# A change to a kernel

A Trainium2 kernel in Tile. Each change is traced through the code before it is run; then its result is given, and at the end why.

## The inputs

From the reference program:

~~~python
D_MODEL = 1024
BATCH = 1
SEQ = 256
DEPTH = 1
DEC_BATCH = 8
DEC_SEQ = 4
PAST_LEN = 1024
PAGE_SIZE = 128
D_PLE = 256
A_GROUPS = 4
A_WIDTH = 128
A_CHUNK = 128
A_DIM = A_GROUPS * A_WIDTH
B_HEADS = 8
B_HEAD_DIM = 64
B_DIM = B_HEADS * B_HEAD_DIM
MOBA_BLOCK = 256
MOBA_TOPK = 3
Q_BLOCK = 64
D_FF = 4 * D_MODEL
IN_DIM = 2 * A_DIM + 3 * B_DIM
EPS = 1e-6
kernel_name = "hymba_gmlp_moba_decode_step"
_drawn_inputs = setup_inputs
def setup_inputs(seed: int = 0) -> dict:
    key = jax.random.key(seed)
    ks = jax.random.split(key, 24)
    n_pages = PAST_LEN // PAGE_SIZE
    n_used = DEC_BATCH * n_pages
    n_pool = n_used + (n_used + 3) // 4
    f32 = jnp.float32
    nrm = lambda k, shp, sc: jax.random.normal(k, shp, f32) * sc
    gain = lambda k, shp: 1.0 + 0.05 * jax.random.normal(k, shp, f32)
    page_table = jax.random.permutation(ks[6], n_pool)[:n_used].reshape(DEC_BATCH, n_pages).astype(jnp.int32)
    return {
        "x_prompt": nrm(ks[0], (BATCH, SEQ, D_MODEL), 1.0),
        "x_sample": nrm(ks[1], (DEC_BATCH, DEC_SEQ, D_MODEL), 1.0),
        "p_prompt": nrm(ks[2], (DEPTH, BATCH, SEQ, D_PLE), 1.0),
        "p_sample": nrm(ks[3], (DEPTH, DEC_BATCH, DEC_SEQ, D_PLE), 1.0),
        "cache_k": nrm(ks[4], (DEPTH, n_pool, PAGE_SIZE, B_HEADS, B_HEAD_DIM), 1.0),
        "cache_v": nrm(ks[5], (DEPTH, n_pool, PAGE_SIZE, B_HEADS, B_HEAD_DIM), 1.0),
        "page_table": page_table,
        "ln1": gain(ks[7], (DEPTH, D_MODEL)),
        "w_in": nrm(ks[8], (DEPTH, D_MODEL, IN_DIM), D_MODEL ** -0.5),
        "a_v_norm": gain(ks[9], (DEPTH, A_GROUPS, A_WIDTH)),
        "a_ws": nrm(ks[10], (DEPTH, A_GROUPS, A_CHUNK, A_CHUNK), A_CHUNK ** -0.5),
        "a_bs": gain(ks[11], (DEPTH, A_GROUPS, A_CHUNK)),
        "q_norm": gain(ks[12], (DEPTH, B_HEAD_DIM)),
        "k_norm": gain(ks[13], (DEPTH, B_HEAD_DIM)),
        "w_out": nrm(ks[14], (DEPTH, A_DIM + B_DIM, D_MODEL), (A_DIM + B_DIM) ** -0.5),
        "ln2": gain(ks[15], (DEPTH, D_MODEL)),
        "w_up": nrm(ks[16], (DEPTH, D_MODEL, D_FF), D_MODEL ** -0.5),
        "w_down": nrm(ks[17], (DEPTH, D_FF, D_MODEL), D_FF ** -0.5),
        "ln3": gain(ks[18], (DEPTH, D_MODEL)),
        "w_ple_gate": nrm(ks[19], (DEPTH, D_MODEL, D_MODEL), D_MODEL ** -0.5),
        "w_ple_proj": nrm(ks[20], (DEPTH, D_PLE, D_MODEL), D_PLE ** -0.5),
        "ple_norm": gain(ks[21], (DEPTH, D_MODEL)),
    }
def setup_inputs(seed=0):
    import zlib
    import numpy as np
    out = dict(_drawn_inputs(seed))
    spreads = {}
    factors = {'a_bs': 2.705, 'q_norm': 8.0, 'ln3': 8.0, 'ple_norm': 3.587}
    for name, (base, spread) in spreads.items():
        noise = np.random.default_rng([zlib.crc32(name.encode()), seed]).standard_normal(out[name].shape)
        drawn = base * np.exp(spread * noise) if base else spread * noise
        out[name] = __import__('jax').numpy.asarray(drawn.astype(out[name].dtype))
    for name, factor in factors.items():
        out[name] = (out[name] * factor).astype(out[name].dtype)
    return out
~~~

## The kernel

This version passes the check below. Lines that stand in the diff are not repeated here, as marked.

~~~python
from contextlib import ExitStack
import concourse.bass as bass
import concourse.tile as tile
from concourse import mybir
from concourse._compat import with_exitstack
F32 = mybir.dt.float32
F32R = mybir.dt.float32r
I32 = mybir.dt.int32
AF = mybir.ActivationFunctionType
OP = mybir.AluOpType
AX = mybir.AxisListType
N = 288
NP = 256
NS = 32
D = 1024
EPS = 1e-6
SCALE = 0.125
NEG = -1e30
NRAW = 4
NHI = 3
# ... lines 21 to 29 stand in the diff
                     y_o, k_o, v_o, s_o):
    nc = tc.nc
    ctx.enter_context(tc.manual_schedule())
    pe, act, dve, pool, sp = nc.tensor, nc.scalar, nc.vector, nc.gpsimd, nc.sync
    sb = ctx.enter_context(tc.tile_pool(name="sb", bufs=1))
    ps = ctx.enter_context(tc.tile_pool(name="ps", bufs=1, space=bass.MemoryType.PSUM))
    uid = [0]
    def stile(shape, tag, bufs=1, dt=F32):
        uid[0] += 1
        return sb.tile(shape, dt, name=f"{tag}_{uid[0]}", tag=tag, bufs=bufs)
    def ptile(tag, bufs):
        uid[0] += 1
        return ps.tile([128, 512], F32, name=f"{tag}_{uid[0]}", tag=tag, bufs=bufs)
    def mm_ps():
        return ptile("mm", 3)
    def misc_ps():
        return ptile("misc", 3)
    def s_ps():
        return ptile("S", 2)
    def tmp():
        return stile([128, N], "tmp", 6)
    pt_sb = stile([1, 64], "pt", dt=I32)
    vec_sb = stile([128, 38], "vec")
    cst = stile([128, 604], "const")
    aws_sb = stile([128, 4, 128], "aws")
    abd_sb = stile([NS, 4, NS], "abd")
    abs_sb = stile([128, 4, 128], "abs")
    ones = stile([128, 128], "ones")
    eps = stile([128, 1], "eps")
    pool.dma_start(pt_sb, pt)
# ... lines 60 to 65 stand in the diff
    plen = lambda k: vec_sb[:, 24 + k:25 + k]
    avn = lambda k: vec_sb[:, 32 + k:33 + k]
    qng = vec_sb[:, 36:37]
    kng = vec_sb[:, 37:38]
    ident = cst[:, 0:128]
    cmask = cst[:, 128:256]
    blk = cst[:, 256:384]
    omask = cst[:, 384:448]
    hmask = cst[:, 448:456]
    sel = cst[:, 456:472]
    iota = cst[:, 472:476]
    tri = cst[:, 476:604]
    h = stile([128, 8, N], "h")
    e = stile([128, 8, N], "e")
    T1 = stile([128, 4 * N], "T1")
# ... lines 81 to 112 stand in the diff
        pe.matmul(out, lhsT=wl, rhs=xh, start=False, stop=stop)
    def split(dh, dl, src, scale=None):
        if scale is None:
            act.activation(dh, src, AF.Copy)
            dve.tensor_tensor(dl, src, dh.bitcast(F32), OP.subtract)
# ... lines 118 to 315 stand in the diff
            pp = slice(64 * hh, 64 * hh + 64)
            p = misc_ps()
            S.append(p)
            tp = (64 * hh, 0)
            pe.matmul(p[:, 0:128], lhsT=qn[pp, j, 0:128], rhs=kn[pp, j, 0:128], start=True, stop=False,
                      tile_position=tp)
            pe.matmul(p[:, 0:128], lhsT=ident, rhs=cmask, start=False, stop=True)
# ... lines 323 to 328 stand in the diff
        for hh in range(2):
            dve.tensor_reduce(mx[:, 2 * hh:2 * hh + 1], S[hh][:, 0:128], AX.X, OP.max)
            dve.tensor_reduce(mx[:, 2 * hh + 1:2 * hh + 2], S[hh][:, 256:512], AX.X, OP.max)
        dve.tensor_scalar(mx, mx, -SCALE, None, op0=OP.mult)
        for hh in range(2):
            act.activation(P[hh][:, 0:128], S[hh][:, 0:128], AF.Exp, bias=mx[:, 2 * hh:2 * hh + 1], scale=SCALE,
# ... lines 335 to 387 stand in the diff
        c0 = 256 * (n % 2)
        for j in range(4):
            for b in range(4):
                q0 = 256 * j + 128 * g + 32 * b
# ... lines 392 to 404 stand in the diff
        b5 = stile([128, 5], "b5", 2)
        dve.tensor_reduce(s1[:, 0:1], bs, AX.X, OP.min)
        dve.scalar_tensor_tensor(w4, bs, s1[:, 0:1], iota, OP.is_le, OP.mult)
        dve.tensor_reduce(s1[:, 1:2], w4, AX.X, OP.max)
        dve.tensor_scalar(b5[:, 0:4], w4, s1[:, 1:2], NEG, op0=OP.is_equal, op1=OP.mult)
        dve.memset(b5[:, 4:5], 0.0)
        dve.tensor_tensor(bm, bm, b5, OP.add)
        dve.tensor_reduce(s1[:, 2:3], bm, AX.X, OP.max)
        dve.tensor_scalar(b5, b5, s1[:, 2:3], SCALE, op0=OP.subtract, op1=OP.mult)
        sm = stile([128, 5], "sm", 2)
        for n in range(4):
# ... lines 416 to 442 stand in the diff
                pe.matmul(st["O"][32 * b:32 * b + 32, :], lhsT=PT[0:NS, 1024 + 32 * b:1056 + 32 * b], rhs=vn_s,
                          start=True, stop=False, tile_position=(0, 32 * b))
        O = st["O"]
        for j in range(2):
            for b in range(4):
                c = 128 * (2 * n + j) + 32 * b
# ... lines 449 to 484 stand in the diff
            act.activation(st["acc"], h[:, m], AF.Square)
# ... lines 486 to 526 stand in the diff
        hid += [t[:, 2 * N * i:2 * N * i + 2 * N] for i in range(7)]
    for nm in ("T5", "T6"):
# ... lines 529 to 589 stand in the diff
    i = np.arange(128)
    c[:, 0:128] = np.eye(128)
    c[:, 128:256] = np.where(i[None, :] <= i[:, None], 0.0, NEG)
    c[:, 256:384] = (i[:, None] // 64 == i[None, :] // 64)
    b4, q = i // 32, (i % 32) // 8
    for g in range(2):
        key = np.arange(32)
        ok = (key[None, :] // 4 == (4 * g + b4)[:, None]) & (key[None, :] % 4 <= q[:, None])
        c[:, 384 + 32 * g:416 + 32 * g] = np.where(ok, 0.0, NEG)
    c[:, 448:456] = (i[:, None] % 8 == np.arange(8)[None, :])
    c[:, 456:472] = (i[:, None] // 8 == np.arange(16)[None, :])
    c[:, 472:476] = np.arange(1, 5)[None, :]
    c[:, 476:604] = (i[:, None] <= i[None, :])
    return c
def kernel(x_prompt, x_sample, p_prompt, p_sample, cache_k, cache_v, page_table,
           ln1, w_in, a_v_norm, a_ws, a_bs, q_norm, k_norm, w_out,
           ln2, w_up, w_down, ln3, w_ple_gate, w_ple_proj, ple_norm):
    import numpy as np
    import concourse.bacc as _bacc
    from concourse.bass_utils import run_bass_kernel_spmd as _run
    A = lambda a: np.asarray(a)
    x = np.concatenate([A(x_prompt).reshape(NP, D), A(x_sample).reshape(NS, D)])
    p = np.concatenate([A(p_prompt).reshape(NP, 256), A(p_sample).reshape(NS, 256)])
    feat = lambda a: a.T.reshape(-1, 128, N).transpose(1, 0, 2)
    def chunks(m, kt, nf):
        a = A(m)
        a = a.reshape(a.shape[0] // (128 * kt), kt, 128, a.shape[1] // nf, nf)
        return a.transpose(3, 0, 2, 1, 4).reshape(-1, 128, 1024)
    wi = A(w_in)[0]
    cols = [wi[:, s:s + 512] for s in (1024, 1536, 2048, 512, 0)]
    wo = A(w_out)[0]
    wall = np.concatenate(
        [chunks(A(w_ple_proj)[0], 2, 512)] + [chunks(c, 8, 128) for c in cols]
        + [chunks(wo[:512], 4, 256), chunks(wo[512:], 4, 256), chunks(A(w_up)[0], 8, 128),
           chunks(A(w_down)[0], 8, 128), chunks(A(w_ple_gate)[0], 8, 128)])
    kc = A(cache_k)[0].reshape(NPOOL, 128, 4, 2, 64).transpose(0, 3, 4, 2, 1).reshape(NPOOL, 128, 512)
    vc = A(cache_v)[0].reshape(NPOOL, 128, 512)
    c8 = lambda a: A(a).reshape(-1, 128).T
    vec = np.concatenate([c8(ln1), c8(ln2), c8(ln3), c8(ple_norm), A(a_v_norm)[0].T,
                          np.tile(A(q_norm)[0], 2)[:, None], np.tile(A(k_norm)[0], 2)[:, None]], axis=1)
    ws = A(a_ws)[0]
    aws = ws.transpose(2, 0, 1)
    abd = np.zeros((8, 4, 4, 8, 4), np.float32)
    for b in range(8):
        abd[b, :, :, b, :] = ws[:, :4, :4].transpose(2, 0, 1)
    ins = {
        "w": wall, "xT": feat(x), "pT": feat(p), "kT": kc, "vP": vc,
        "pt": A(page_table).reshape(1, 64), "vec": vec, "const": _constants(),
        "aws": aws, "abd": abd.reshape(NS, 4, NS), "abs": A(a_bs)[0],
    }
    ins = {k: np.ascontiguousarray(v) for k, v in ins.items()}
    outs = {"y_o": (128, 8, N), "k_o": (128, 4, N), "v_o": (128, 4, N), "s_o": (128, 4, NS)}
    nc = _bacc.Bacc("TRN2", target_bir_lowering=False, num_devices=1)
    args = [nc.dram_tensor(k, v.shape, mybir.dt.from_np(v.dtype), kind="ExternalInput").ap() for k, v in ins.items()]
    args += [nc.dram_tensor(k, s, F32, kind="ExternalOutput").ap() for k, s in outs.items()]
    with tile.TileContext(nc) as tc:
        tile_decode_step(tc, *args)
    r = _run(nc, [ins], core_ids=[0]).results[0]
    tok = lambda a: np.ascontiguousarray(np.asarray(a).transpose(2, 1, 0).reshape(a.shape[2], -1))
    y, k, v, s = (tok(r[n]) for n in outs)
    return (y[:NP].reshape(1, NP, D), y[NP:].reshape(8, 4, D),
            k[:NP].reshape(1, 1, NP, 8, 64), v[:NP].reshape(1, 1, NP, 8, 64),
            k[NP:].reshape(1, 8, 4, 8, 64), v[NP:].reshape(1, 8, 4, 8, 64),
            s.reshape(1, 8, 4, 4, 128))
~~~

## The check

Each version is built for the chip and then run in the instruction-level simulator with its race detector on. The run must end, and the outputs must be finite and agree with the reference within bounds. A version can fail by a data race, a semaphore race, a deadlock, NaN or inf, wrong values, a read of memory that it has not written, or a refusal by the build. The simulator fills memory that was never written with NaN and refuses most reads of bytes that still belong to an earlier tile. Tile gives a tile its slot at its first write; tiles of one tag take their slots in the order in which the code first writes them, while other ready work may be reordered; a deadlock over slots is found when the kernel is built. The race detector takes semaphore waits and drains, with what follows from them, as order. Queue order serves between TensorE's matmuls and transposes, except in the row-tile case below; on another engine it does not order a compute instruction's write after an earlier compute instruction's read, whatever the distance. It also counts as data races, when nothing orders them, two engines on one PSUM bank and 32-partition quadrant, reads included; two matmuls from different row tiles of one tiling mode into one bank and quadrant; and two Pool instructions in which different Q7 cores both read or both write the same 16 partitions, the cores being counted from each operand's start partition. A wait on an engine's compute instruction covers its earlier compute instructions. Most reads of SBUF or PSUM bytes last written under another tensor's name are refused, padding included.

## Change 1, to the kernel above

~~~diff
--- before.py
+++ after.py
@@ -21,9 +21,10 @@
 NKV = 4
 N_IN = 20
 NPOOL = 80
+POOL_PAGES = (1, 4, 7)
 ORDER = (
-    "w w w w w w w w w K w w w K w w w K w w w K w w V w w V G G V G G V "
-    "K A K A K A K A V V V o o V o o O O O O"
+    "p p q l q q l m q k l k K k k v K v v v K a a a K a u u V u u V G G V G G V "
+    "A K A K A K A K o o V V V V o o O O O O"
 ).split()
 @with_exitstack
 def tile_decode_step(ctx: ExitStack, tc: tile.TileContext, w, xT, pT, kT, vP, pt, vec, const, aws, abd, abs_,
@@ -60,6 +61,8 @@
     pool.dma_start(vec_sb, vec)
     dve.memset(ones, 1.0)
     dve.memset(eps, EPS)
+    heps = stile([128, 1], "heps")
+    dve.memset(heps, -0.5 * EPS)
     ln1 = lambda k: vec_sb[:, k:k + 1]
     ln2 = lambda k: vec_sb[:, 8 + k:9 + k]
     ln3 = lambda k: vec_sb[:, 16 + k:17 + k]
@@ -81,32 +84,79 @@
     Qbd = stile([128, 4 * N], "T6")
     pool.memset(Qbd, 0.0)
     Qb = Qbd[:, :1024].rearrange("p (j b q h) -> p j b q h", j=4, b=8, q=4, h=8)
+    NW = w.shape[0]
     raw, hi, lo = {}, {}, {}
-    def load_w(c):
-        if c >= w.shape[0]:
+    def load_w(c, parts=1):
+        if c >= NW:
             return
         raw[c] = stile([128, 1024], "raw", NRAW)
-        sp.dma_start(raw[c], w[c])
-    def split_w(c):
-        if c >= w.shape[0] or c in hi:
+        n = 1024 // parts
+        for i in range(parts):
+            sp.dma_start(raw[c][:, n * i:n * i + n], w[c][:, n * i:n * i + n])
+    def split_hi(c, a=0, b=1024):
+        if c >= NW:
             return
-        hi[c] = stile([128, 1024], "hi", NHI, F32R)
-        act.activation(hi[c], raw[c], AF.Copy)
-        lo[c] = stile([128, 1024], "lo", NHI, F32R)
-        dve.tensor_tensor(lo[c], raw[c], hi[c].bitcast(F32), OP.subtract)
+        if a == 0:
+            hi[c] = stile([128, 1024], "hi", NHI, F32R)
+        act.activation(hi[c][:, a:b], raw[c][:, a:b], AF.Copy)
+    def split_lo(c, a=0, b=1024):
+        if c >= NW:
+            return
+        if a == 0:
+            lo[c] = stile([128, 1024], "lo", NHI, F32R)
+        dve.tensor_tensor(lo[c][:, a:b], raw[c][:, a:b], hi[c][:, a:b].bitcast(F32), OP.subtract)
     kvt = {}
     def load_kv(t):
         if t >= 16:
             return
         kvt[t] = stile([128, 4096], "kv", NKV)
-        kind, g, n = (t // 4) % 2, t // 8, t % 4
+        g, kind, n = t // 8, (t // 4) % 2, t % 4
         for i in range(8):
             b4, j = i // 2, i % 2
-            eng = pool if i in (1, 4, 7) else sp
+            eng = pool if i in POOL_PAGES else sp
             idx = (4 * g + b4) * 8 + 2 * n + j
             page = eng.value_load(pt_sb[0:1, idx:idx + 1], min_val=0, max_val=NPOOL - 1)
             src = (vP if kind else kT)[bass.ds(page, 1)].rearrange("o p f -> p (o f)")
             eng.dma_start(kvt[t][:, 512 * i:512 * (i + 1)], src)
+    pending = []
+    def advance(entry):
+        r = next(entry[1], None)
+        if r is not None:
+            pending.append([r, entry[1]])
+    def start(gen):
+        advance([0, gen])
+    def due(first):
+        if first:
+            for q in pending:
+                q[0] -= 1
+        while True:
+            q = next((q for q in pending if (q[0] == 0)), None)
+            if q is None:
+                return
+            pending.remove(q)
+            r = next(q[1], None)
+            if r is not None:
+                pending.append([r if r else -0.5, q[1]])
+    def step(unit=None, weights=None):
+        if weights is not None:
+            split_hi(weights + 2)
+        for q in pending:
+            q[0] = 0 if q[0] == -0.5 else q[0]
+        due(True)
+        if unit is not None:
+            r = next(unit, None)
+            if r is not None:
+                pending.append([r, unit])
+        if weights is not None:
+            split_lo(weights + 2)
+            load_w(weights + 2 + NRAW)
+        for q in pending:
+            if q[0] == -0.5:
+                q[0] = 0
+        due(False)
+    def drain():
+        while pending:
+            step()
     def mm3(out, wh, wl, xh, xl, start, stop):
         pe.matmul(out, lhsT=wh, rhs=xh, start=start, stop=False)
         pe.matmul(out, lhsT=wh, rhs=xl, start=False, stop=False)
@@ -118,198 +168,193 @@
         else:
             act.activation(dh, src, AF.Copy, scale=scale)
             dve.scalar_tensor_tensor(dl, src, scale, dh.bitcast(F32), OP.mult, OP.subtract)
-    def rstd_of(ssum, scale, rows=N):
-        s = tmp()
-        act.activation(s, ssum, AF.Sqrt, bias=eps, scale=scale)
-        return s
     def stat(src, lhsT):
         p = misc_ps()
         pe.matmul(p[:, :N], lhsT=lhsT, rhs=src, start=True, stop=True)
         return p[:, :N]
-    def rstd_full(acc):
-        p = stat(acc, ones)
-        s = rstd_of(p, 1.0 / D)
-        r = stile([128, N], "rs", 2)
-        dve.reciprocal(r, s)
-        return r
-    pend = []
-    def later(n, fn):
-        pend.append([n, fn])
-    def pump():
-        for q in pend:
-            q[0] -= 1
-        while True:
-            ready = [q for q in pend if q[0] <= 0]
-            if not ready:
-                break
-            q = ready[0]
-            pend.remove(q)
-            q[1]()
+    def rsqrt_act(ss, count):
+        y, v, y2 = tmp(), tmp(), tmp()
+        act.activation(y, ss, AF.Abs_reciprocal_sqrt, bias=eps, scale=1.0 / count)
+        act.activation(v, ss, AF.Identity, bias=heps, scale=-0.5 / count)
+        act.activation(y2, y, AF.Square)
+        return y, v, y2
+    def rsqrt_dve(r, y, v, y2):
+        dve.tensor_tensor(v, v, y2, OP.mult)
+        dve.scalar_tensor_tensor(r, v, 1.5, y, OP.add, OP.mult)
+    def g_rstd(name, acc):
+        t = rsqrt_act(stat(acc, ones), D)
+        yield 0
+        st[name] = stile([128, N], "rs", 2)
+        rsqrt_dve(st[name], *t)
+    st = {}
+    def k8(c, A, B, p=None):
+        p = mm_ps() if p is None else p
+        for k in range(8):
+            s = slice(128 * k, 128 * k + 128)
+            mm3(p[:, :N], hi[c][:, s], lo[c][:, s], A[:, k], B[:, k], k == 0, k == 7)
+        return p[:, :N]
     p_sb = stile([128, 2, N], "T5")
     sp.dma_start(p_sb, pT)
-    load_w(0)
+    load_w(0, 2)
+    load_w(1)
     sp.dma_start(h[:, 0:4], xT[:, 0:4])
+    load_w(2)
     sp.dma_start(h[:, 4:8], xT[:, 4:8])
-    for c in range(1, NRAW):
-        load_w(c)
+    load_w(3)
     pool.dma_start(cst, const)
-    pool.dma_start(aws_sb, aws)
-    pool.dma_start(abd_sb, abd)
-    pool.dma_start(abs_sb, abs_.partition_broadcast(128))
-    for t in range(NKV):
-        load_kv(t)
+    load_kv(0)
     ph = T1[:, :2 * N].bitcast(F32R).rearrange("p (k n) -> p k n", k=2)
     pl = T1[:, 2 * N:].bitcast(F32R).rearrange("p (k n) -> p k n", k=2)
     split(ph, pl, p_sb)
-    split_w(0)
-    load_w(NRAW)
-    split_w(1)
-    load_w(NRAW + 1)
+    for i in range(2):
+        split_hi(0, 512 * i, 512 * i + 512)
+        split_lo(0, 512 * i, 512 * i + 512)
+    load_w(4)
+    split_hi(1)
+    split_lo(1)
+    load_w(5)
     Ah = stile([128, 8, N], "Ah", dt=F32R)
     Al = stile([128, 8, N], "Al", dt=F32R)
     sqx = [stile([128, 4, N], "T2"), stile([128, 4, N], "T3")]
-    for k in range(8):
-        split(Ah[:, k], Al[:, k], h[:, k], ln1(k))
     xacc = [tmp(), tmp()]
-    for i in range(2):
+    def x_split(i):
+        for k in range(4 * i, 4 * i + 4):
+            split(Ah[:, k], Al[:, k], h[:, k], ln1(k))
+    def x_stat(i):
         act.activation(sqx[i], h[:, 4 * i:4 * i + 4], AF.Square)
         dve.tensor_reduce(xacc[i], sqx[i].rearrange("p k n -> p n k"), AX.X, OP.add)
-    dve.tensor_tensor(xacc[0], xacc[0], xacc[1], OP.add)
-    st = {}
-    def mask_aws():
-        dve.tensor_tensor(aws_sb, aws_sb, tri[:, None, :].to_broadcast([128, 4, 128]), OP.mult)
-        dve.tensor_tensor(abd_sb, abd_sb, tri[0:NS, None, 0:NS].to_broadcast([NS, 4, NS]), OP.mult)
-    wn = [0]
-    def k8(c, A, B):
-        p = mm_ps()
-        H, L = hi[c], lo[c]
-        for k in range(8):
-            s = slice(128 * k, 128 * k + 128)
-            mm3(p[:, :N], H[:, s], L[:, s], A[:, k], B[:, k], k == 0, k == 7)
-        return p[:, :N]
-    eacc = stile([128, N], "acc", 1)
-    def u_ple(c):
-        H, L = hi[c], lo[c]
+    x_split(0)
+    def u_p(c):
         for j in range(4):
             m = 4 * c + j
             p = mm_ps()
             for k in range(2):
                 s = slice(512 * k + 128 * j, 512 * k + 128 * j + 128)
-                mm3(p[:, :N], H[:, s], L[:, s], ph[:, k], pl[:, k], k == 0, k == 1)
+                mm3(p[:, :N], hi[c][:, s], lo[c][:, s], ph[:, k], pl[:, k], k == 0, k == 1)
             act.activation(e[:, m], p[:, :N], AF.Copy)
-            if m == 0:
-                dve.tensor_tensor(eacc, e[:, m], e[:, m], OP.mult)
-            else:
-                q = tmp()
-                act.activation(q, p[:, :N], AF.Square)
-                dve.tensor_tensor(eacc, eacc, q, OP.add)
+        x_split(1) if c == 0 else None
+        yield 1
+        x_stat(c)
         if c == 1:
-            def fin():
-                r = rstd_full(eacc)
-                def fin2():
-                    for m in range(8):
-                        dve.scalar_tensor_tensor(e[:, m], e[:, m], plen(m), r, OP.mult, OP.mult)
-                later(6, fin2)
-            later(7, fin)
-            later(1, lambda: st.__setitem__("r1", rstd_full(xacc[0])))
-    def norm_later(dst, sq, lhsT, scale, g, n=1, then=None):
-        def f():
-            p = stat(sq, lhsT)
-            s = rstd_of(p, scale)
-            r = tmp()
-            dve.reciprocal(r, s)
-            dve.scalar_tensor_tensor(dst, dst, g, r, OP.mult, OP.mult)
-            if then:
-                then()
-        later(n, f)
-    def new(name, tag):
-        st[name] = stile([128, 4, N], tag)
-        return st[name]
-    def q_done():
-        qn = st["q"]
-        for j in range(4):
+            dve.tensor_tensor(xacc[0], xacc[0], xacc[1], OP.add)
+            yield 1
+            t = rsqrt_act(stat(xacc[0], ones), D)
+            yield 0
+            st["r1"] = stile([128, N], "rs", 2)
+            rsqrt_dve(st["r1"], *t)
+    def g_embed():
+        acc = stile([128, N], "eacc")
+        act.activation(acc, e[:, 0], AF.Square)
+        for m in range(1, 8):
+            yield 1
+            q = tmp()
+            act.activation(q, e[:, m], AF.Square)
+            dve.tensor_tensor(acc, acc, q, OP.add)
+        yield 1
+        t = rsqrt_act(stat(acc, ones), D)
+        yield 0
+        r = stile([128, N], "rs", 2)
+        rsqrt_dve(r, *t)
+        for m in range(8):
+            yield 1
+            dve.scalar_tensor_tensor(e[:, m], e[:, m], plen(m), r, OP.mult, OP.mult)
+    def in_tile(c, name, tag):
+        j = (c - 2) % 4
+        if j == 0:
+            st[name] = stile([128, 4, N], tag)
+        return j, st[name][:, j]
+    def u_qk(c, name, tag, g):
+        p = k8(c, Ah, Al, s_ps() if c in (2, 3) else None)
+        yield 2 if c == 2 else 1
+        j, dst = in_tile(c, name, tag)
+        dve.tensor_tensor(dst, p, st["r1"], OP.mult)
+        sq = tmp()
+        act.activation(sq, dst, AF.Square)
+        yield 1
+        t = rsqrt_act(stat(sq, blk), 64)
+        yield 0
+        r = tmp()
+        rsqrt_dve(r, *t)
+        dve.scalar_tensor_tensor(dst, dst, g, r, OP.mult, OP.mult)
+        if name == "q":
             for hh in range(2):
                 pp = slice(64 * hh, 64 * hh + 64)
-                src = qn[pp, j, NP:N].rearrange("p (b q) -> p b q", b=8)
-                (dve if hh else pool).tensor_copy(Qb[pp, j, :, :, 2 * j + hh], src)
-    def k_done():
-        act.dma_start(k_o, st["k"])
+                src = dst[pp, NP:N].rearrange("p (b q) -> p b q", b=8)
+                if hh:
+                    act.activation(Qb[pp, j, :, :, 2 * j + hh], src, AF.Copy)
+                else:
+                    dve.tensor_copy(Qb[pp, j, :, :, 2 * j + hh], src)
+        elif j == 3:
+            yield 2
+            act.dma_start(k_o, st["k"])
     def nat(src, dst_p, dst_s):
         p = misc_ps()
         for c in range(2):
             pe.transpose(p[:, 128 * c:128 * c + 128], src[:, 128 * c:128 * c + 128], ident)
         pe.transpose(p[0:NS, 256:384], src[:, NP:N], ident)
         act.activation(dst_p, p[:, 0:256].rearrange("p (c f) -> p c f", c=2), AF.Copy)
-        dve.tensor_copy(dst_s, p[0:NS, 256:384])
+        act.activation(dst_s, p[0:NS, 256:384], AF.Copy)
     vn_p = stile([128, 2, 512], "vnp")
     vn_s = stile([NS, 512], "vns")
-    def u_in(c):
-        i = c - 2
-        grp, j = i // 4, i % 4
+    def u_v(c):
         p = k8(c, Ah, Al)
-        name = "qkvau"[grp]
-        if j == 0:
-            new(name, ["T2", "T3", "T4", "T5", "T1"][grp])
-        dst = st[name][:, j]
-        def evac():
-            dve.tensor_tensor(dst, p, st["r1"], OP.mult)
-            if grp < 2:
-                q = tmp()
-                act.activation(q, dst, AF.Square)
-                then = None
-                if j == 3:
-                    then = q_done if grp == 0 else k_done
-                norm_later(dst, q, blk, 1.0 / 64, qng if grp == 0 else kng, 1, then)
-            elif grp == 2:
-                f = slice(128 * j, 128 * j + 128)
-                later(1, lambda: nat(dst, vn_p[:, :, f], vn_s[:, f]))
-                if j == 3:
-                    act.dma_start(v_o, st["v"])
-            else:
-                act.activation(dst, dst, AF.Gelu_apprx_tanh)
-                if grp == 3:
-                    st[f"sq{j}"] = q = stile([128, 384], "PP" if j < 2 else "PPT", 2)[:, :N]
-                    act.activation(q, dst, AF.Square)
-                    if j == 3:
-                        def all_va():
-                            for jj in range(4):
-                                p2 = stat(st[f"sq{jj}"], ones)
-                                s = rstd_of(p2, 1.0 / 128)
-                                r = tmp()
-                                dve.reciprocal(r, s)
-                                d = st["a"][:, jj]
-                                dve.scalar_tensor_tensor(d, d, avn(jj), r, OP.mult, OP.mult)
-                            def fin():
-                                act.dma_start(s_o, st["a"][:, :, NP:N])
-                                for jj in range(4):
-                                    t = stile([128, 384], "PP" if jj < 2 else "PPT", 2)
-                                    st[f"an{jj}"] = t
-                                    nat(st["a"][:, jj], t[:, :256].rearrange("p (c f) -> p c f", c=2), t[0:NS, 256:384])
-                            later(2, fin)
-                        later(1, all_va)
-        if c == 2:
-            later(1, evac)
-        else:
-            evac()
+        yield 1
+        j, dst = in_tile(c, "v", "T4")
+        dve.tensor_tensor(dst, p, st["r1"], OP.mult)
+        yield 1
+        f = slice(128 * j, 128 * j + 128)
+        nat(dst, vn_p[:, :, f], vn_s[:, f])
+        if j == 3:
+            act.dma_start(v_o, st["v"])
+    def u_a(c):
+        p = k8(c, Ah, Al)
+        yield 1
+        j, dst = in_tile(c, "a", "T5")
+        dve.tensor_tensor(dst, p, st["r1"], OP.mult)
+        act.activation(dst, dst, AF.Gelu_apprx_tanh)
+        sq = stile([128, 384], "PP" if j < 2 else "PPT", 2)[:, :N]
+        act.activation(sq, dst, AF.Square)
+        yield 4 - j
+        t = rsqrt_act(stat(sq, ones), 128)
+        yield 0
+        r = tmp()
+        rsqrt_dve(r, *t)
+        dve.scalar_tensor_tensor(dst, dst, avn(j), r, OP.mult, OP.mult)
+        yield 1
+        t = stile([128, 384], "PP" if j < 2 else "PPT", 2)
+        st[f"an{j}"] = t
+        nat(dst, t[:, :256].rearrange("p (c f) -> p c f", c=2), t[0:NS, 256:384])
+        if j == 3:
+            act.dma_start(s_o, st["a"][:, :, NP:N])
+    def u_u(c):
+        p = k8(c, Ah, Al)
+        yield 1
+        j, dst = in_tile(c, "u", "T1")
+        dve.tensor_tensor(dst, p, st["r1"], OP.mult)
+        act.activation(dst, dst, AF.Gelu_apprx_tanh)
     def mix():
         if "m" not in st:
             st["m"] = (stile([128, 8, N], "Ah", dt=F32R), stile([128, 8, N], "Al", dt=F32R))
         return st["m"]
     def u_g(g):
-        Mh, Ml = mix()
         an = st[f"an{g}"]
         p = misc_ps()
         for c in range(2):
-            pe.matmul(p[:, 128 * c:128 * c + 128], lhsT=an[:, 128 * c:128 * c + 128], rhs=aws_sb[:, g, :], start=True, stop=True)
+            pe.matmul(p[:, 128 * c:128 * c + 128], lhsT=an[:, 128 * c:128 * c + 128], rhs=aws_sb[:, g, :],
+                      start=True, stop=True)
         pe.matmul(p[:, NP:N], lhsT=an[0:NS, 256:384], rhs=abd_sb[:, g, :], start=True, stop=True)
+        yield 1
+        Mh, Ml = mix()
         t = tmp()
         dve.tensor_tensor(t[:, :NP].rearrange("p (c t) -> p c t", c=2), p[:, :NP].rearrange("p (c t) -> p c t", c=2),
                           abs_sb[:, g:g + 1, :].to_broadcast([128, 2, 128]), OP.add)
         dve.tensor_tensor(t[:, NP:].rearrange("p (b t) -> p b t", b=8), p[:, NP:N].rearrange("p (b t) -> p b t", b=8),
                           abs_sb[:, g:g + 1, 0:4].to_broadcast([128, 8, 4]), OP.add)
         dve.tensor_tensor(t, t, st["u"][:, g], OP.mult)
-        split(Mh[:, g], Ml[:, g], t)
-    def u_a(j):
+        act.activation(Mh[:, g], t, AF.Copy)
+        yield 0
+        dve.tensor_tensor(Ml[:, g], t, Mh[:, g].bitcast(F32), OP.subtract)
+    def u_A(j):
         qn, kn = st["q"], st["k"]
         S = []
         for hh in range(2):
@@ -323,6 +368,7 @@
             pe.matmul(p[:, 256:512], lhsT=qn[pp, j, 128:256], rhs=kn[pp, j, 0:256], start=True, stop=False,
                       tile_position=tp)
             pe.matmul(p[:, 384:512], lhsT=ident, rhs=cmask, start=False, stop=True)
+        yield 1
         mx = stile([128, 4], "pmx", 2)
         sm = stile([128, 4], "psm", 2)
         P = [stile([128, 384], "PP", 2) for _ in range(2)]
@@ -335,53 +381,37 @@
                            accum_out=sm[:, 2 * hh:2 * hh + 1])
             act.activation(P[hh][:, 128:384], S[hh][:, 256:512], AF.Exp, bias=mx[:, 2 * hh + 1:2 * hh + 2],
                            scale=SCALE, accum_out=sm[:, 2 * hh + 1:2 * hh + 2])
+        yield 0
         dve.reciprocal(sm, sm)
         for hh in range(2):
             dve.tensor_scalar(P[hh][:, 0:128], P[hh][:, 0:128], sm[:, 2 * hh:2 * hh + 1], None, op0=OP.mult)
             dve.tensor_scalar(P[hh][:, 128:384], P[hh][:, 128:384], sm[:, 2 * hh + 1:2 * hh + 2], None, op0=OP.mult)
-        def stage2():
-            PT = []
-            for hh in range(2):
-                p = misc_ps()
-                pe.transpose(p[:, 0:128], P[hh][:, 0:128], ident)
-                pe.transpose(p[:, 128:256], P[hh][:, 128:256], ident)
-                pe.transpose(p[:, 256:384], P[hh][:, 256:384], ident)
-                t = stile([128, 384], "PPT", 2)
-                act.activation(t, p[:, 0:384], AF.Copy)
-                PT.append(t)
-            def stage3():
-                Mh, Ml = mix()
-                p = misc_ps()
-                for hh in range(2):
-                    f = slice(128 * j + 64 * hh, 128 * j + 64 * hh + 64)
-                    pp = slice(64 * hh, 64 * hh + 64)
-                    pe.matmul(p[pp, 0:256], lhsT=vn_p[:, 0, f], rhs=PT[hh][:, 0:256], start=True, stop=False,
-                              tile_position=(0, 64 * hh))
-                    pe.matmul(p[pp, 128:256], lhsT=vn_p[:, 1, f], rhs=PT[hh][:, 256:384], start=False, stop=True,
-                              tile_position=(0, 64 * hh))
-                split(Mh[:, 4 + j, :NP], Ml[:, 4 + j, :NP], p[:, 0:256])
-            later(1, stage3)
-        later(1, stage2)
-    kvn = [0]
-    def u_kv():
-        t = kvn[0]
-        kvn[0] += 1
-        kind, g, n = (t // 4) % 2, t // 8, t % 4
-        (u_k if kind == 0 else u_v)(g, n, kvt[t])
-        load_kv(t + NKV)
-    def u_k(g, n, kt):
-        kt = kt.rearrange("p (b j c s) -> p b j c s", b=4, j=2, c=4)
-        if n == 0:
-            st["bs"] = stile([128, 4], "bs", 2)
-            st["bm"] = stile([128, 5], "bm", 2)
-            st["ow"] = stile([128, NS], "ow", 2)
-        if n == 3:
+        yield 1
+        PT = []
+        for hh in range(2):
             p = misc_ps()
-            for j in range(4):
-                pe.matmul(p[:, 0:NS], lhsT=Qbd[:, 256 * j + 128 * g:256 * j + 128 * g + 128], rhs=st["k"][:, j, NP:N],
-                          start=j == 0, stop=j == 3)
-            dve.tensor_tensor(st["ow"], p[:, 0:NS], omask[:, 32 * g:32 * g + 32], OP.add)
-            dve.tensor_reduce(st["bm"][:, 4:5], st["ow"], AX.X, OP.max)
+            for c in range(3):
+                pe.transpose(p[:, 128 * c:128 * c + 128], P[hh][:, 128 * c:128 * c + 128], ident)
+            PT.append(stile([128, 384], "PPT", 2))
+            if hh:
+                dve.tensor_copy(PT[hh], p[:, 0:384])
+            else:
+                act.activation(PT[hh], p[:, 0:384], AF.Copy)
+        yield 1
+        Mh, Ml = mix()
+        p = misc_ps()
+        for hh in range(2):
+            f = slice(128 * j + 64 * hh, 128 * j + 64 * hh + 64)
+            pp = slice(64 * hh, 64 * hh + 64)
+            pe.matmul(p[pp, 0:256], lhsT=vn_p[:, 0, f], rhs=PT[hh][:, 0:256], start=True, stop=False,
+                      tile_position=(0, 64 * hh))
+            pe.matmul(p[pp, 128:256], lhsT=vn_p[:, 1, f], rhs=PT[hh][:, 256:384], start=False, stop=True,
+                      tile_position=(0, 64 * hh))
+        yield 1
+        split(Mh[:, 4 + j, :NP], Ml[:, 4 + j, :NP], p[:, 0:256])
+    def u_K(t):
+        g, n = t // 8, t % 4
+        kt = kvt[t].rearrange("p (b j c s) -> p b j c s", b=4, j=2, c=4)
         if n % 2 == 0:
             st[f"S{n // 2}"] = s_ps()
         S = st[f"S{n // 2}"]
@@ -392,13 +422,25 @@
                 pe.matmul(S[32 * b:32 * b + 32, c0:c0 + 256].rearrange("p (j s) -> p j s", j=2),
                           lhsT=Qbd[:, q0:q0 + 32], rhs=kt[:, b, :, j, :],
                           start=j == 0, stop=j == 3, tile_position=(0, 32 * b))
-        dve.tensor_reduce(st["bs"][:, n:n + 1], S[:, c0:c0 + 256], AX.X, OP.add)
-        dve.tensor_reduce(st["bm"][:, n:n + 1], S[:, c0:c0 + 256], AX.X, OP.max)
         if n == 3:
-            softmax(g)
-    def softmax(g):
+            po = misc_ps()
+            for j in range(4):
+                pe.matmul(po[:, 0:NS], lhsT=Qbd[:, 256 * j + 128 * g:256 * j + 128 * g + 128],
+                          rhs=st["k"][:, j, NP:N], start=j == 0, stop=j == 3)
+        load_kv(t + NKV)
+        yield 1
+        if n == 0:
+            st["bs"] = stile([128, 4], "bs", 2)
+            st["bm"] = stile([128, 5], "bm", 2)
+            st["ow"] = stile([128, NS], "ow", 2)
         bs, bm, ow = st["bs"], st["bm"], st["ow"]
+        dve.tensor_reduce(bs[:, n:n + 1], S[:, c0:c0 + 256], AX.X, OP.add)
+        dve.tensor_reduce(bm[:, n:n + 1], S[:, c0:c0 + 256], AX.X, OP.max)
+        if n < 3:
+            return
         S0, S1 = st["S0"], st["S1"]
+        dve.tensor_tensor(ow, po[:, 0:NS], omask[:, 32 * g:32 * g + 32], OP.add)
+        dve.tensor_reduce(bm[:, 4:5], ow, AX.X, OP.max)
         P = stile([128, 4 * N], "T4")
         s1 = stile([128, 8], "s1", 2)
         w4 = stile([128, 4], "w4", 2)
@@ -416,27 +458,28 @@
             act.activation(P[:, 256 * n:256 * n + 256], (S0, S1)[n // 2][:, 256 * (n % 2):256 * (n % 2) + 256],
                            AF.Exp, bias=b5[:, n:n + 1], scale=SCALE, accum_out=sm[:, n:n + 1])
         act.activation(P[:, 1024:1056], ow, AF.Exp, bias=b5[:, 4:5], scale=SCALE, accum_out=sm[:, 4:5])
+        yield 0
         rs = stile([128, 1], "rsum", 2)
         dve.tensor_reduce(rs, sm, AX.X, OP.add)
         dve.reciprocal(rs, rs)
         st[f"rs{g}"] = rs
-        def trans():
-            PT = stile([128, 4 * N], "PT")
-            for i in range(2):
-                p = misc_ps()
-                for c in range(4):
-                    pe.transpose(p[:, 128 * c:128 * c + 128], P[:, 512 * i + 128 * c:512 * i + 128 * c + 128], ident)
-                if i:
-                    dve.tensor_copy(PT[:, 512 * i:512 * i + 512], p)
-                else:
-                    act.activation(PT[:, 512 * i:512 * i + 512], p, AF.Copy)
+        yield 1
+        PT = stile([128, 4 * N], "PT")
+        for i in range(2):
             p = misc_ps()
-            pe.transpose(p[0:NS, 0:128], P[:, 1024:1056], ident)
-            dve.tensor_copy(PT[0:NS, 1024:1152], p[0:NS, 0:128])
-            st[f"PT{g}"] = PT
-        later(1, trans)
-    def u_v(g, n, vt):
-        PT = st[f"PT{g}"]
+            for c in range(4):
+                pe.transpose(p[:, 128 * c:128 * c + 128], P[:, 512 * i + 128 * c:512 * i + 128 * c + 128], ident)
+            if i:
+                dve.tensor_copy(PT[:, 512 * i:512 * i + 512], p)
+            else:
+                act.activation(PT[:, 512 * i:512 * i + 512], p, AF.Copy)
+        p = misc_ps()
+        pe.transpose(p[0:NS, 0:128], P[:, 1024:1056], ident)
+        dve.tensor_copy(PT[0:NS, 1024:1152], p[0:NS, 0:128])
+        st[f"PT{g}"] = PT
+    def u_V(t):
+        g, n = t // 8, t % 4
+        PT, vt = st[f"PT{g}"], kvt[t]
         if n == 0:
             st["O"] = s_ps()
             for b in range(4):
@@ -449,36 +492,41 @@
                 v0 = 512 * (2 * b + j)
                 pe.matmul(O[32 * b:32 * b + 32, :], lhsT=PT[:, c:c + 32], rhs=vt[:, v0:v0 + 512],
                           start=False, stop=n == 3 and j == 1, tile_position=(0, 32 * b))
-        if n == 3:
-            Om = stile([128, 512], "Om")
-            dve.scalar_tensor_tensor(Om.rearrange("p (h d) -> p h d", h=8), O.rearrange("p (h d) -> p h d", h=8),
-                                     st[f"rs{g}"], hmask[:, :, None].to_broadcast([128, 8, 64]), OP.mult, OP.mult)
-            def fin():
-                Mh, Ml = mix()
-                p = misc_ps()
-                for j in range(4):
-                    pe.matmul(p[:, 16 * j:16 * j + 16], lhsT=Om[:, 128 * j:128 * j + 128], rhs=sel,
-                              start=True, stop=True)
-                t = slice(NP + 16 * g, NP + 16 * g + 16)
-                split(Mh[:, 4:8, t], Ml[:, 4:8, t], p[:, 0:64].rearrange("p (j t) -> p j t", j=4))
-            later(1, fin)
+        load_kv(t + NKV)
+        if n < 3:
+            return
+        yield 1
+        Om = stile([128, 512], "Om")
+        dve.scalar_tensor_tensor(Om.rearrange("p (h d) -> p h d", h=8), O.rearrange("p (h d) -> p h d", h=8),
+                                 st[f"rs{g}"], hmask[:, :, None].to_broadcast([128, 8, 64]), OP.mult, OP.mult)
+        yield 1
+        Mh, Ml = mix()
+        p = misc_ps()
+        for j in range(4):
+            pe.matmul(p[:, 16 * j:16 * j + 16], lhsT=Om[:, 128 * j:128 * j + 128], rhs=sel, start=True, stop=True)
+        yield 1
+        tk = slice(NP + 16 * g, NP + 16 * g + 16)
+        split(Mh[:, 4:8, tk], Ml[:, 4:8, tk], p[:, 0:64].rearrange("p (j t) -> p j t", j=4))
     def u_out(c, half):
         Mh, Ml = mix()
-        H, L = hi[c], lo[c]
         i = (c - 22) % 4
+        P = []
+        for jj in range(2):
+            p = mm_ps()
+            P.append(p)
+            for k in range(4):
+                s = slice(256 * k + 128 * jj, 256 * k + 128 * jj + 128)
+                mm3(p[:, :N], hi[c][:, s], lo[c][:, s], Mh[:, 4 * half + k], Ml[:, 4 * half + k], k == 0, k == 3)
+        yield 1
         for jj in range(2):
             m = 2 * i + jj
-            p = mm_ps()
-            for k in range(4):
-                s = slice(256 * k + 128 * jj, 256 * k + 128 * jj + 128)
-                mm3(p[:, :N], H[:, s], L[:, s], Mh[:, 4 * half + k], Ml[:, 4 * half + k], k == 0, k == 3)
-            dve.tensor_tensor(h[:, m], h[:, m], p[:, :N], OP.add)
+            dve.tensor_tensor(h[:, m], h[:, m], P[jj][:, :N], OP.add)
             if half:
-                if m % 2 == 0:
-                    st[f"L{m // 2}"] = stile([128, 4 * N], f"T{m // 2 + 1}")
-                t = st[f"L{m // 2}"].bitcast(F32R).rearrange("p (k s n) -> p k s n", k=2, s=2)
-                residual(m, t[:, m % 2, 0], t[:, m % 2, 1], ln2(m))
-    def residual(m, dh, dl, g):
+                if jj == 0:
+                    st[f"L{i}"] = stile([128, 4 * N], f"T{i + 1}")
+                t = st[f"L{i}"].bitcast(F32R).rearrange("p (k s n) -> p k s n", k=2, s=2)
+                residual(m, t[:, jj, 0], t[:, jj, 1], ln2(m), pool if 0 < m < 7 else dve)
+    def residual(m, dh, dl, g, eng):
         split(dh, dl, h[:, m], g)
         if m == 0:
             st["acc"] = stile([128, N], "acc", 1)
@@ -486,41 +534,36 @@
         else:
             q = tmp()
             act.activation(q, h[:, m], AF.Square)
-            dve.tensor_tensor(st["acc"], st["acc"], q, OP.add)
-    def step_w(fn):
-        c = wn[0]
-        wn[0] += 1
-        split_w(c + 1)
-        split_w(c + 2)
-        load_w(c + 2 + NRAW)
-        fn(c)
-        pump()
-    gi, ai = 0, 0
+            eng.tensor_tensor(st["acc"], st["acc"], q, OP.add)
+    def mask_aws():
+        pool.dma_start(aws_sb, aws)
+        pool.dma_start(abd_sb, abd)
+        pool.dma_start(abs_sb, abs_.partition_broadcast(128))
+        pool.affine_select(out=aws_sb, in_=aws_sb, pattern=[[0, 4], [1, 128]], compare_op=OP.is_ge, fill=0.0, base=0,
+                           channel_multiplier=-1)
+        pool.affine_select(out=abd_sb, in_=abd_sb, pattern=[[0, 4], [1, NS]], compare_op=OP.is_ge, fill=0.0, base=0,
+                           channel_multiplier=-1)
+    wn, kn, cnt = 0, 0, {"g": 0, "A": 0}
+    units = {
+        "p": u_p, "q": lambda c: u_qk(c, "q", "T2", qng), "k": lambda c: u_qk(c, "k", "T3", kng), "v": u_v, "a": u_a,
+        "u": u_u, "o": lambda c: u_out(c, 0), "O": lambda c: u_out(c, 1),
+    }
     for op in ORDER:
-        if op == "w":
-            c = wn[0]
-            step_w(u_ple if c < 2 else u_in)
-            if c == 8:
-                mask_aws()
+        if op in units:
+            step(units[op](wn), wn)
+            wn += 1
         elif op in "KV":
-            u_kv()
-            pump()
-        elif op == "G":
-            while pend and gi == 0:
-                pump()
-            u_g(gi)
-            gi += 1
-            pump()
-        elif op == "A":
-            u_a(ai)
-            ai += 1
-            pump()
-        elif op == "o":
-            step_w(lambda c: u_out(c, 0))
-        elif op == "O":
-            while pend and wn[0] == 26:
-                pump()
-            step_w(lambda c: u_out(c, 1))
+            step((u_K if op == "K" else u_V)(kn))
+            kn += 1
+        elif op in "GA":
+            step((u_g if op == "G" else u_A)(cnt.setdefault(op, 0)))
+            cnt[op] += 1
+        elif op == "-":
+            step()
+        elif op == "m":
+            mask_aws()
+        elif op == "l":
+            load_kv(len(kvt))
     hid = []
     for s in range(4):
         t = stile([128, 4096], "kv", NKV)
@@ -529,61 +572,67 @@
         t = stile([128, 4 * N], nm)
         hid += [t[:, 2 * N * i:2 * N * i + 2 * N] for i in range(2)]
     hid = [t.bitcast(F32R).rearrange("p (s n) -> p s n", s=2) for t in hid]
-    class Lk:
+    class Parts:
         def __init__(self, s):
             self.s = s
         def __getitem__(self, ix):
             k = ix[1]
             return st[f"L{k // 2}"].bitcast(F32R).rearrange("p (k s n) -> p k s n", k=2, s=2)[:, k % 2, self.s]
-    Lh, Ll = Lk(0), Lk(1)
-    def up_evac(m, p):
+    def u_up(c, m):
+        if m == 1:
+            yield from ()
+        p = k8(c, Parts(0), Parts(1))
+        yield 2 if m == 0 else 1
         t, r = tmp(), tmp()
         dve.tensor_tensor(t, p, st["r2"], OP.mult)
         dve.scalar_tensor_tensor(r, t, 0.0, t, OP.max, OP.mult)
-        split(hid[m][:, 0], hid[m][:, 1], r)
-    for m in range(32):
-        def up(c):
-            p = k8(c, Lh, Ll)
-            if m == 0:
-                later(1, lambda: st.__setitem__("r2", rstd_full(st["acc"])))
-                later(1, lambda: up_evac(m, p))
-            else:
-                up_evac(m, p)
-        if m == 1:
-            pump()
-        step_w(up)
-    while pend:
-        pump()
-    Gh = stile([128, 8, N], "Ah", dt=F32R)
-    Gl = stile([128, 8, N], "Al", dt=F32R)
-    for m in range(8):
-        p = mm_ps()
-        for kg in range(4):
-            def dn(c):
-                H, L = hi[c], lo[c]
-                for k in range(8):
-                    s = slice(128 * k, 128 * k + 128)
-                    x = hid[8 * kg + k]
-                    mm3(p[:, :N], H[:, s], L[:, s], x[:, 0], x[:, 1], kg == 0 and k == 0, kg == 3 and k == 7)
-            step_w(dn)
+        act.activation(hid[m][:, 0], r, AF.Copy)
+        yield 0
+        dve.tensor_tensor(hid[m][:, 1], r, hid[m][:, 0].bitcast(F32), OP.subtract)
+    def rstd_at(n, name):
+        yield n
+        yield from g_rstd(name, st["acc"])
+    def u_dn(c, m, kg):
+        if kg == 0:
+            st["dp"] = mm_ps()
+        p = st["dp"]
+        for k in range(8):
+            s = slice(128 * k, 128 * k + 128)
+            x = hid[8 * kg + k]
+            mm3(p[:, :N], hi[c][:, s], lo[c][:, s], x[:, 0], x[:, 1], kg == 0 and k == 0, kg == 3 and k == 7)
+        if kg < 3:
+            return
+        yield 1
         dve.tensor_tensor(h[:, m], h[:, m], p[:, :N], OP.add)
-        residual(m, Gh[:, m], Gl[:, m], ln3(m))
-    def gate_evac(m, p):
+        residual(m, Gh[:, m], Gl[:, m], ln3(m), dve)
+    def u_gate(c, m):
+        p = k8(c, Gh, Gl)
+        yield 2 if m == 0 else 1
         t = tmp()
         dve.tensor_tensor(t, p, st["r3"], OP.mult)
         act.activation(t, t, AF.Sigmoid)
         dve.tensor_tensor(t, t, e[:, m], OP.mult)
         dve.tensor_tensor(h[:, m], t, h[:, m], OP.add)
         sp.dma_start(y_o[:, m], h[:, m])
+    for m in range(32):
+        if m == 1:
+            start(rstd_at(1, "r2"))
+        step(u_up(wn, m), wn)
+        wn += 1
+    Gh = stile([128, 8, N], "Ah", dt=F32R)
+    Gl = stile([128, 8, N], "Al", dt=F32R)
     for m in range(8):
-        def gt(c):
-            p = k8(c, Gh, Gl)
-            if m == 0:
-                later(1, lambda: st.__setitem__("r3", rstd_full(st["acc"])))
-                later(1, lambda: gate_evac(0, p))
-            else:
-                gate_evac(m, p)
-        step_w(gt)
+        for kg in range(4):
+            if (m, kg) == (0, 2):
+                start(g_embed())
+            step(u_dn(wn, m, kg), wn)
+            wn += 1
+    for m in range(8):
+        if m == 1:
+            start(rstd_at(1, "r3"))
+        step(u_gate(wn, m), wn)
+        wn += 1
+    drain()
 def _constants():
     import numpy as np
     c = np.zeros((128, 604), np.float32)
~~~

### Trace

1. The diff, hunk by hunk.
 - Constants: `POOL_PAGES`, a new `ORDER`.
 - `heps` [128,1], set to -0.5*EPS.
 - Weights: `load_w` in parts, and `split_w` divided into `split_hi` and `split_lo` (tags raw 4, hi 3, lo 3). `load_kv` has its index line rewritten. A generator scheduler arrives: `pending`, `due`, `step`, `drain`.
 - Norms: `rstd_of` and `rstd_full` become `rsqrt_act` (three `tmp` tiles) and `rsqrt_dve`; `g_rstd` is new, and `k8` gains an optional `p`.
 - Prologue: x is split in halves, only `load_kv(0)` is issued, and the mask inputs move later.
 - Units `u_p`, `g_embed`, `u_qk`, `u_v`, `u_a`, `u_u`, `u_g`, `u_A`, `u_K`, `u_V`, `u_out` become generators over T1 to T5, PP, PPT, PT, S, misc and mm.
 - `residual` may add on Pool; `mask_aws` uses `affine_select`.
 - MLP and gate loops become generators, with `rstd_at` and `drain()`.

2. Counts in `ORDER`. The weight units are p 2, q 4, k 4, v 4, a 4, u 4, o 4, O 4, which is 30, so the first MLP chunk is 30. The KV units run K 0-3, V 4-7, K 8-11, V 12-15, agreeing with `kind = (t // 4) % 2`. `load_kv(0)` and three `l` give tiles 0 to 3 before K0, and each unit then loads t+4 after its own matmuls. The indices agree.

3. Rotation of weights. In step w, `split_hi(w+2)` takes the hi slot of chunk w-1, whose matmuls are already issued; w and w+1 hold the other two. `split_lo(w+2)` precedes `load_w(w+6)`, which takes raw slot w+2. First trip: chunks 0 to 5 are loaded and 0 and 1 split, then step 0 splits 2 and loads 6. At the last trips `c >= NW` returns. This closes.

4. Can a generator be stranded at -0.5? `step` turns -0.5 to 0 before `due(True)`, which would decrement it to -1. That needs two successive `yield 0`. `u_qk` yields 1 (2 for c == 2),1,0,2; `u_A` 1,0,1,1,1; `u_K` 1,0,1; `u_a` 1,4-j,0,1. No pair of zeros exists, so a `yield 0` made in `due(True)` resumes in the same step's `due(False)`. Important consequence: every generator due in one step runs its pre-zero part before any of them runs its post-zero part.

5. r1. `u_p(1)` finishes xacc in step 2, runs `rsqrt_act` in step 3 and writes `st["r1"]` at the end of step 3. `u_qk(2)` yields 2 in step 2 and first reads r1 in step 4, as does `u_qk(3)`. Written before read.

6. The Newton step and masks. v = -0.5(ss/count + EPS), y ≈ rsqrt, r = (v*y² + 1.5)*y, which is right. `affine_select` keeps column - partition >= 0, which equals `tri`. Pool's adds in `residual` use SBUF only. Space: the large tags sum to 207856 bytes before the change, about 1 KiB of small tiles comes on top, and `eacc` adds 1152; the total near 210.5 thousand is below about 212,800.

7. How many `tmp` slots can be held? The tag has 6. `rsqrt_act` takes y, v, y2. All are read by `rsqrt_dve` only after the `yield 0`; there `v` is updated in place, which frees y2, and then r, one more `tmp`, is written while y and v are still read.
 In step 5, qk2 and qk3 both run `rsqrt_act` (6 live) and qk4 then writes sq4, a seventh. DVE's `v*y2` of qk2 frees one for sq4, and r of qk2 needs another. The PE `stat(sq4)` of step 6 reads only sq4 and can release it. That is tight, yet no cycle is forced if the build lets PE go ahead.

8. Does `u_a` stack more? The order is `K a a a K a u`. Let a0 be step T.
 - a0: unit T, evacuation T+1, `yield 4 - j` = 4, due T+5.
 - a1: unit T+1, evacuation T+2, yields 3, due T+5.
 - a2: unit T+2, evacuation T+3, yields 2, due T+5.
 - K3 is T+3; a3 is T+4, with its evacuation at T+5, and its stat at T+6.
 The intervening K is a `step` too and decrements, so a0, a1 and a2 meet at T+5. The square tiles are PP and PPT, not `tmp`, so they do not count.

9. Step T+5 by hand. `due(True)` runs `t = rsqrt_act(stat(sq, ones), 128)` for a0, a1, a2, nine `tmp` tiles in code order: y0 v0 s0, y1 v1 s1, y2 v2 s2 (s for the squares). Six slots are taken by s1. y2 must wait for a release.
 In `due(False)` DVE runs `v0 *= s0`, freeing s0; y2 takes that slot. Held now: y0, v0, y1, v1, s1, y2. v2 needs a slot.
 The next DVE instruction writes r0 from v0 and y0, and `r = tmp()` also needs one. y0 and v0 are not released until r0 is written.

10. Could reordering open it? Suppose `v1 *= s1` is allowed ahead of r0: s1 is freed and v2 takes it. Held: y0, v0, y1, v1, y2, v2, exactly six. s2 comes next in tag order and has no slot; r0, r1, r2 come after it and have none either. y_i and v_i are read last by the write of r_i, and every r_i needs a slot. No PE matmul or DMA reads any of these six tiles, so the escape of step 7 is absent. The cycle closes under every order of ready work.

11. Was this held off elsewhere? The removed `all_va` wrote s and r and consumed them within each jj, so at most a few were live. `tmp` still says 6 in the unchanged line.

12. The remaining places, briefly. K11's PT is built two steps later, before V12. V15's last `split` falls in the `due(True)` of O's first step, ahead of its matmuls. `an0` to `an3` exist before G0. `rs` holds r1, r2, embed, r3 with two slots, each free in time. r2 and r3 are written before their readers at up and gate step 2. No other fault shows.

13. Weighing: the `tmp` exhaustion at T+5 is certain and is found over slots while the kernel is built, before any simulated access. The q-phase squeeze of step 7 would give the same kind of failure if stricter. The forecast is a deadlock.

Verdict before the run: it deadlocks (chance of passing: 5 in 100).

### Result

The version deadlocked.

~~~text
DeadlockException: Deadlock detected!
Tile kv_238_1833 (needed by I-1853, InstDMACopy from kernel.py::120) is waiting for a slot of tag 'kv' of pool 'sb' (bufs=4); all of that tag's slots are held by kv_113_844, kv_147_1083, kv_165_1302, kv_184_1519.
Tile tmp_206_1677 (needed by I-1680, InstActivation from kernel.py::178) is waiting for a slot of tag 'tmp' of pool 'sb' (bufs=6); all of that tag's slots are held by tmp_197_1660, tmp_198_1661, tmp_201_1668, tmp_202_1669, tmp_203_1670, tmp_205_1676.
Tile raw_233_1804 (needed by I-1805, InstDMACopy from kernel.py::95) is waiting for a slot of tag 'raw' of pool 'sb' (bufs=4); all of that tag's slots are held by raw_176_1457, raw_181_1492, raw_193_1651, raw_215_1729.
If the tiles on a line above must be live at the same time, raise bufs= for their tag or give some of them another tag.
  line 694, in kernel: with tile.TileContext(nc) as tc:
~~~

## Trying a fix

Steps 9 and 10 found it: `tmp_206` is v2, wanted by the `Identity` activation of the third `rsqrt_act`; the six holders are y0, v0, y1, v1, s1 and y2. A repair must let r0 be written without a seventh slot.

~~~diff
--- before.py
+++ after.py
@@ -274,5 +274,5 @@
         t = rsqrt_act(stat(sq, blk), 64)
         yield 0
-        r = tmp()
+        r = t[2]
         rsqrt_dve(r, *t)
         dve.scalar_tensor_tensor(dst, dst, g, r, OP.mult, OP.mult)
@@ -318,5 +318,5 @@
         t = rsqrt_act(stat(sq, ones), 128)
         yield 0
-        r = tmp()
+        r = t[2]
         rsqrt_dve(r, *t)
         dve.scalar_tensor_tensor(dst, dst, avn(j), r, OP.mult, OP.mult)
~~~

The square is dead once `v` has taken it in, so r can overwrite it. DVE then finishes r0 and the scaling of `dst` with no new slot, which frees y0, v0 and s0 for y2, v2 and s2. The same holds in `u_qk`. Values and space stay as they were. The square's tile now lives until the scaling, but nothing there waits on a later activation. The remaining risk is a fault in the later phases that the deadlock hid. Chance of passing: 77 in 100.

The patched version passed the check.

The pass confirms that writing r over the square removes the deadlock, and no second fault showed; the patched version was not run on a chip. The patch cures the fault for the check, with the values and the batched norms kept. The fix's text said that a repair must do without a seventh slot. That was too strict: the message names more slots for the tag as another way, which was not tried. No run tested the `u_qk` hunk alone, so its need is not proven.

## Why change 1 failed

The rule is that a slot returns only after its tile's last use, and slots of one tag are granted in the code's write order. When all slots of a tag are held, and the tiles in them can be released only after a result is written, that result must not itself need a fresh slot of the tag. Here this follows from the slot order that the check states and from `"tmp", 6`. Before the change, `all_va` finished r and the scaling for one `jj` before it began the next.

On a chip. The build stops while the instructions are being ordered, so no program exists and nothing reaches a chip.

The trace in hindsight. The forecast was right. Steps 8 to 10 decided it, and the message bears them out. Step 10 allowed the DVE product of a1 to move ahead and still found s2 and every r without a slot; that variant was not run. Step 7's doubt over the q phase is settled by the failing build itself, in which the `tmp` tiles of that phase, written earlier in the code, had been given slots before the tag stopped in the a phase. That step 6's space total fits is borne out by the pass, as the patch adds no slot. The trace named no second fault, and the patched version showed none.

To carry over. When a scheduler splits units into a first part and a later part, work out which units fall due in one step, and count the slots that all their first parts hold before the first second part runs. Include the result tile whose write is what releases them.
